# A change to a kernel

A Trainium2 kernel in raw Bass. Each change is traced through the code before it is run; then its result is given, and at the end why.

## The inputs

From the reference program:

~~~python
D_MODEL = 1024
BATCH = 1
SEQ = 1024
DEPTH = 1
DEC_BATCH = 8
DEC_SEQ = 8
PAST_LEN = 8192
PAGE_SIZE = 128
EPS = 1e-6
CONV_W = 4
LRU_WIDTH = D_MODEL
LRU_BLOCKS = 16
LRU_BLOCK = LRU_WIDTH // LRU_BLOCKS
LRU_C = 8.0
GLA_HEADS = 4
GLA_DK = D_MODEL // (2 * GLA_HEADS)
GLA_DV = D_MODEL // GLA_HEADS
GLA_RANK = 16
GLA_TAU = 16.0
GLA_CHUNK = 64
SSD_HEADS = 16
SSD_HEADDIM = D_MODEL // SSD_HEADS
SSD_WIDTH = SSD_HEADS * SSD_HEADDIM
SSD_GROUPS = 2
SSD_STATE = 64
SSD_CHUNK = 64
SSD_CONV_CH = SSD_WIDTH + 2 * SSD_GROUPS * SSD_STATE
MEM_TOKENS = 256
XA_HEADS = 4
XA_HD = D_MODEL // XA_HEADS
D_FF = 256 * (-(-(8 * D_MODEL) // (3 * 256)))
N_BRANCH = 3
IN_SIZES = (LRU_WIDTH, LRU_WIDTH,
            GLA_HEADS * GLA_DK, GLA_HEADS * GLA_DK, GLA_HEADS * GLA_DV, GLA_HEADS * GLA_DV, GLA_RANK,
            SSD_WIDTH, SSD_CONV_CH, SSD_HEADS,
            N_BRANCH * D_MODEL)
N_IN = sum(IN_SIZES)
kernel_name = 'hybrid_lru_gla_ssd_decoder_step'
~~~

The reference program's inputs, by name, type and shape:

~~~text
x_prompt: float32 [1, 1024, 1024]
x_sample: float32 [8, 8, 1024]
mem_prompt: float32 [1, 256, 1024]
state_lru_h: float32 [1, 8, 1024]
state_lru_conv: float32 [1, 8, 3, 1024]
state_gla_S: float32 [1, 8, 4, 128, 256]
state_ssd_h: float32 [1, 8, 16, 64, 64]
state_ssd_conv: float32 [1, 8, 3, 1280]
cache_mem_k: float32 [1, 8, 256, 4, 256]
cache_mem_v: float32 [1, 8, 256, 4, 256]
norm_mix: float32 [1, 1024]
w_in: float32 [1, 1024, 10528]
lru_conv_w: float32 [1, 4, 1024]
lru_conv_b: float32 [1, 1024]
lru_wa: float32 [1, 16, 64, 64]
lru_ba: float32 [1, 1024]
lru_wx: float32 [1, 16, 64, 64]
lru_bx: float32 [1, 1024]
lru_lambda: float32 [1, 1024]
w_lru_out: float32 [1, 1024, 1024]
gla_w_alpha: float32 [1, 16, 512]
gla_b_alpha: float32 [1, 512]
gla_norm: float32 [1, 256]
w_gla_out: float32 [1, 1024, 1024]
ssd_conv_w: float32 [1, 4, 1280]
ssd_conv_b: float32 [1, 1280]
ssd_dt_bias: float32 [1, 16]
ssd_a_log: float32 [1, 16]
ssd_d: float32 [1, 16]
ssd_norm: float32 [1, 1024]
w_ssd_out: float32 [1, 1024, 1024]
w_mix_out: float32 [1, 1024, 1024]
norm_xattn: float32 [1, 1024]
norm_mem: float32 [1, 1024]
w_xq: float32 [1, 1024, 1024]
w_xk: float32 [1, 1024, 1024]
w_xv: float32 [1, 1024, 1024]
w_xo: float32 [1, 1024, 1024]
norm_ffn: float32 [1, 1024]
w_ffn_gate: float32 [1, 1024, 2816]
w_ffn_up: float32 [1, 1024, 2816]
w_ffn_down: float32 [1, 2816, 1024]
norm_final: float32 [1024]
~~~

## The kernel

This version passes the check below. Parts that the changes do not touch are left out, as marked.

~~~python
from contextlib import ExitStack
import concourse.bass as bass
from concourse import mybir
F32 = mybir.dt.float32
F32R = mybir.dt.float32r
ALU = mybir.AluOpType
ACT = mybir.ActivationFunctionType
AX_X = mybir.AxisListType.X
P = 128
D = 1024
DT = D // P
LP = 1024
NB = 8
LS = 8
TS = NB * LS
T = LP + TS
TT = LP // P
GROUPS = [(0, 384), (384, 384), (768, 320)]
# ... lines 19 to 25 left out
M = 256
XH, XD = 4, 256
PAIRS = NB // 2
MEM_JOBS = [(kind, t) for kind in ("mk", "mv") for t in range(DT)]
MEM_BEHIND = [f"ob2_{t}" for t in range(2, DT - 1)] + [f"mx{t}" for t in range(DT)] + [f"xq{t}" for t in range(1, 4)]
MEM_JOB = dict(zip(MEM_BEHIND, MEM_JOBS))
FF = 2816
FT = FF // P
FC = FT // 2
# ... lines 35 to 40 stand in the diff
R_NMIX, R_NX, R_NFFN, R_NFIN, R_NMEM, R_NSSD, R_GLA, NROW = 40, 41, 42, 43, 44, 45, 46, 47
Q_CONV, Q_CW, Q_CB, QROW = 0, 24, 28, 29
def gap_parts(b, tiles, gaps):
    parts, steps = {}, 3 * DT
    todo = [(t, g) for t in tiles for g in range(len(GROUPS))]
    at = 0
    for gap, n in gaps:
        parts[gap] = []
        while n:
            m = min(n, steps - at)
            parts[gap].append((f"og{b}_{todo[0][0]}", *todo[0], at, at + m))
            at, n = at + m, n - m
            if at == steps:
                at = 0
# ... lines 55 to 78 left out
def plan():
# ... lines 80 to 85 left out
        for name, t, g, first, end in GAPS[key]:
# ... lines 87 to 92 left out
    def use(tiles, *names, n=len(GROUPS)):
        for name in names:
            banks(name, n)
        if len(tiles) == 2 and len(w) % SLOTS == SLOTS - 1:
            tiles = tiles[::-1]
        w.extend((*tile, f"{names[-1]}:{n - 1}") for tile in tiles)
# ... lines 99 to 190 left out
    for c in range(TT):
# ... lines 192 to 200 left out
        if 1 <= c <= PAIRS:
            banks(f"so{c - 1}", 1)
# ... lines 203 to 216 stand in the diff
            jobs.append(f"fd{FC - 1}_{t}:{g}")
# ... lines 218 to 222 left out
WLIST, JOBS = plan()
RING = 6
JOB, _uses, _turn = {}, [0] * RING, 0
for _name in JOBS:
    _bank = OWN_BANK.get(_name, _turn)
    if _name not in OWN_BANK:
        _turn = (_turn + 1) % RING
    JOB[_name] = (_bank, _uses[_bank])
    _uses[_bank] += 1
# ... lines 232 to 237 stand in the diff
    I, O = ins, outs
    ctx = ExitStack()
    with ctx:
        def sb(name, shape, dt=F32):
            return ctx.enter_context(nc.sbuf_tensor(name, shape, dt))
        def sem(name):
            return ctx.enter_context(nc.semaphore(name))
# ... lines 245 to 251 stand in the diff
        Hh = at("Hh", [P, DT, T], F32R, 0)
        Hl = at("Hl", [P, DT, T], F32R, HALF)
        Yh = at("Yh", [P, DT, T], F32R, 2 * HALF)
# ... lines 255 to 260 stand in the diff
        MNl = at("MNl", [P, DT, M], F32R, 4 * HALF - 4 * DT * M)
        MAh = at("MAh", [P, DT, M], F32R, 4 * (DT - 2) * T)
        MAl = at("MAl", [P, DT, M], F32R, HALF + 4 * (DT - 2) * T)
        Q = at("Q", [P, DT, T], F32, 3 * HALF)
        Fh = at("Fh", [P, 2, 2, T], F32R, 3 * HALF)
        Fl = at("Fl", [P, 2, 2, T], F32R, 3 * HALF + 16 * T)
        Wh = at("Wh", [P, SLOTS, DT, P], F32R, 4 * HALF + 4 * SLOTS * DT * P)
        Wr = at("Wr", [P, SLOTS, DT, P], F32, 4 * HALF)
        Wl = at("Wl", [P, SLOTS, DT, P], F32R, 4 * HALF)
        WK = sb("WK", [P, 8 * WT])
# ... lines 271 to 279 left out
        YT = sb("YT", [P, T // 2])
        rmask = YT[:].bitcast(mybir.dt.bfloat16)
        PV = sb("PV", [P, DT, NROW])
# ... lines 283 to 288 left out
        NSC = sb("NSC", [P, DT])
# ... lines 290 to 292 left out
        def wk(i, n=WT, off=0):
            return WK[:, i * WT + off:i * WT + off + n]
        PS = ctx.enter_context(nc.psum_tensor("PS", [P, RING, 512], F32))
# ... lines 296 to 341 left out
        KVh = at("KVh", [P, DT, T], F32, 0)
        KVl = at("KVl", [P, DT, T], F32, HALF)
# ... lines 344 to 353 left out
        for _which, _b, _i, _ in KV_LOADS:
            _loads[_i] += 1
            KV_AT[_which, _b] = (_i, 32 * _loads[_i])
        def KV(i):
            col = M * (1 + i // 2)
# ... lines 359 to 366 left out
            return wk(c % 2, D).rearrange("p (k t) -> p k t", k=DT)
# ... lines 368 to 377 stand in the diff
            return wk(1)[:, 0:T] if t % 2 == 0 else YA[:, min(t + 2, DT - 1)]
# ... lines 379 to 390 left out
        ps_ready = [sem(f"ps_ready{i}") for i in range(RING)]
        ps_free = [sem(f"ps_free{i}") for i in range(RING)]
        w_loaded = [sem(f"w_loaded{i}") for i in range(SLOTS)]
        w_split = sem("w_split")
        w_hi = sem("w_hi")
# ... lines 396 to 400 left out
        stored = sem("stored")
        pack_cols = sem("pack_cols")
# ... lines 403 to 408 stand in the diff
        def read(eng, name):
            i, n = JOB[name]
            eng.wait_ge(ps_free[i], n + 1)
        def free_bank(eng, name):
            i, n = JOB[name]
            if n:
                eng.wait_ge(ps_free[i], n)
        def branch_done(eng, b):
            if b == 0:
                eng.wait_ge(S("y_lo"), DT)
            elif b == 1:
                eng.wait_ge(S("gy_lo"), GH)
# ... lines 421 to 426 left out
        def gate_stored(eng, b, t):
# ... lines 428 to 430 left out
            for i in range(2):
                eng.wait_ge(S(f"m_put{i}"), 16 * (GATE_PUTS[2] + (3 * t + 4 - i) // 2))
        def gla_state_in(eng, h, b):
            eng.wait_ge(S(f"sb_in{b % 4}"), 16 * (h * 2 + b // 4 + 1))
        def bank(name):
            return PS[:, JOB[name][0]]
        def done(ins, name):
            ins.then_inc(ps_ready[JOB[name][0]], 1)
        def freed(ins, name):
            ins.then_inc(ps_free[JOB[name][0]], 1)
        n_stores = [0]
        sems = {}
        def S(name):
# ... lines 444 to 449 stand in the diff
            return ap.unsqueeze(2).broadcast_to([ap.shape[0], ap.shape[1], n])
# ... lines 451 to 454 left out
        def _(sp):
            src = {"in": "w_in", "lru_out": "w_lru_out", "gla_out": "w_gla_out", "ssd_out": "w_ssd_out",
                   "mix": "w_mix_out", "xk": "w_xk", "xv": "w_xv", "xq": "w_xq", "xo": "w_xo",
                   "fg": "w_ffn_gate", "fu": "w_ffn_up"}
            def first_vectors():
                sp.wait_ge(packs_zero, 2)
                for row, name, n in ((R_CW, "lru_conv_w", CW), (R_CB, "lru_conv_b", 1), (R_BA, "lru_ba", 1),
# ... lines 462 to 464 left out
                    src = I[name][0] if n > 1 else I[name]
# ... lines 466 to 481 left out
                for c in range(3, TT + 1):
                    sp.wait_ge(S("x_scaled"), c - 2)
                    sp.dma_start(XS(c)[0:P if c < TT else TS], x_rows(c)).then_inc(S(f"x_in{c % 3}"), 16)
            def load_caches():
                ready(sp, f"xq{DT - 1}:2")
                for which, b, i, free in KV_LOADS:
                    if free:
                        ready(sp, free)
# ... lines 490 to 499 stand in the diff
                    ready(sp, f"sw{PAIRS - 1}:0")
                if kind == "fd":
                    c, half = col
                    tile = I["w_ffn_down"][0, 2 * c * P:(2 * c + 2) * P, half * 512:half * 512 + 512]
                    dst = Wr[:, n % SLOTS].rearrange("p (k a) m -> p k (a m)", k=2)
                    sp.dma_start(dst, tile.rearrange("(k p) m -> p k m", p=P)).then_inc(w_loaded[n % SLOTS], 16)
                elif kind == "lowdt":
                    for i, start in enumerate((C_LOW, C_DT)):
                        tile = I["w_in"][0, :, start:start + 64]
                        ins = sp.dma_start(Wr[:, n % SLOTS, :, 64 * i:64 * i + 64], tile.rearrange("(k p) m -> p k m", p=P))
                        ins.then_inc(w_loaded[n % SLOTS] if i else S("dt_in"), 16)
# ... lines 511 to 516 stand in the diff
                read(sp, f"yt{c}:1")
                sp.dma_start(y, Out(c)).then_inc(S("out"), 16)
            sp.wait_ge(S("out"), 16 * (TT + 1))
        @block.gpsimd
        def _(pool):
            chain = [0]
            def link(ins):
                chain[0] += 1
                ins.then_inc(masks, 1)
                pool.wait_ge(masks, chain[0])
# ... lines 527 to 553 left out
            splits = [0]
            def split_to(end):
                for n in range(splits[0], min(end, NW)):
# ... lines 557 to 564 stand in the diff
            split_to(FIRST_W["in", C_Z + 7 * P] + 1 + SLOTS)
            def weight_x(q, part=None):
                c, g = divmod(q, 2)
# ... lines 568 to 598 left out
            split_to(w0 + DT)
            pool.wait_ge(S("wx2"), 2)
            weight_x(q, "skip")
# ... lines 602 to 607 stand in the diff
            def project_group(name, w, g, Rh, Rl, last=True):
                t0, n = GROUPS[g]
# ... lines 610 to 617 left out
            def fill(gap):
                for name, t, g, first, end in GAPS[gap]:
# ... lines 620 to 624 left out
                    for s in range(first, end):
                        L, R = ((Wh, Hh), (Wh, Hl), (Wl, Hh))[s % 3]
# ... lines 627 to 630 left out
            def project(name, w, Rh, Rl):
                pe.wait_ge(w_split, w + 1)
                for g in range(len(GROUPS)):
                    project_group(name, w, g, Rh, Rl)
            def project_by_tile(names, w, by_tile, between={}):
                pe.wait_ge(w_split, w + 2)
                for name in names:
                    for g in range(len(GROUPS)):
                        free_bank(pe, f"{name}:{g}")
                for k in range(DT):
                    if k in between:
                        between[k]()
                    pe.wait_ge(S(by_tile[0]), by_tile[1] + k + 1)
                    for j, name in enumerate(names):
                        for i, (L, R) in enumerate(((Wh, Hh), (Wh, Hl), (Wl, Hh))):
                            for g, (t0, n) in enumerate(GROUPS):
                                mm = pe.matmul(bank(f"{name}:{g}")[:, 0:n], L[:, (w + j) % SLOTS, k, :],
                                               R[:, k, t0:t0 + n], start=(k == 0 and i == 0),
                                               stop=(k == DT - 1 and i == 2))
                                if k == DT - 1 and i == 2:
                                    done(mm, f"{name}:{g}")
# ... lines 652 to 680 left out
            def turn(out, in_, n):
                return pe.transpose(out, in_, ident[0:n, 0:n])
# ... lines 683 to 774 left out
            for h in range(GH):
                A = [YA[:, i] for i in (2 * h, 2 * h + 1, DT + 2 * h, DT + 2 * h + 1)]
# ... lines 777 to 1064 left out
                if t in (1, 3):
                    turn_kv(f"kt{t // 2}", KT_m[:, 2 * t - 2:2 * t + 2], f"mk{2 * t + 1}")
# ... lines 1067 to 1073 stand in the diff
                        .then_inc(S("nrm_mm"), 1)
            project_by_tile(("xq0", "xq1"), FIRST_W["xq", 0], ("nrm_lo", 0),
                            {3: lambda: sum_norm(0, (0, 1)), 5: lambda: sum_norm(0, (2,))})
# ... lines 1077 to 1168 left out
            for c in range(TT):
# ... lines 1170 to 1184 left out
                if 1 <= c <= PAIRS:
                    turn_sample_out(c - 1)
# ... lines 1187 to 1200 stand in the diff
                        mm = pe.matmul(bank(f"{name}:{g}")[:, 0:n], lhsT, R[:, e % 2, k, t0:t0 + n],
                                       start=(k == 0 and i == 0), stop=(k == 1 and i == 2))
                done(mm, f"{name}:{g}")
            def turn_result(c):
                n = P if c < TT else TS
                name = f"yt{c}"
                read(pe, f"fd{FC - 1}_{DT - 1}:{c // 3}")
# ... lines 1208 to 1229 stand in the diff
                    if (g, t) in LAST:
# ... lines 1231 to 1234 left out
        def _(act):
            chain = [0]
            def link(ins):
                chain[0] += 1
                ins.then_inc(act_chain, 1)
                act.wait_ge(act_chain, chain[0])
# ... lines 1241 to 1455 left out
            for h in range(GH):
                A = [YA[:, i] for i in (2 * h, 2 * h + 1, DT + 2 * h, DT + 2 * h + 1)]
# ... lines 1458 to 1762 left out
            def square(i, k):
                if k >= 3:
                    act.wait_ge(S("nrm_sum"), NSUM * i + k - 2)
                if k < DT - 1:
                    act.activation(wk(4 + k % 2)[:, 0:T] if k else SQ[i], X[:, k], ACT.Square).then_inc(S("nrm_sq"), 1)
                    return
                for t0, n in GROUPS:
                    act.activation(wk(4 + k % 2)[:, t0:t0 + n], X[:, k, t0:t0 + n], ACT.Square).then_inc(S("nrm_sq"), 1)
            def roots(i):
                for part, (t0, n) in enumerate(SUM_GROUPS):
                    act.wait_ge(S("nrm_mm"), 3 * i + part + 1)
                    act.activation(SQ[i][:, t0:t0 + n], PM[:, part % 2, 0:n], ACT.Sqrt, bias=EPSC[:], scale=1.0 / D)\
                        .then_inc(S("nrm_std"), 1)
            def hi_scaled(k, row):
                act.activation(Hh[:, k], X[:, k], ACT.Copy, scale=PV[:, k, row:row + 1]).then_inc(S("nrm_hi"), 1)
# ... lines 1778 to 1851 left out
            def sample_probs(j):
# ... lines 1853 to 1855 left out
                for i in range(2):
                    col = 4 * (j % 2) + i
# ... lines 1858 to 1877 left out
            for c in range(TT):
# ... lines 1879 to 1888 left out
                if c < PAIRS:
# ... lines 1890 to 1920 stand in the diff
                ready(act, f"yt{c}:1")
# ... lines 1922 to 1924 left out
                act.activation(st, st, ACT.Sqrt, bias=EPSC[0:n], scale=1.0 / D).then_inc(S("nrm_std"), 1)
            act.wait_ge(stored, 16 * n_stores[0])
        @block.vector
        def _(dve):
            chain = [0]
            def link(ins):
                chain[0] += 1
                ins.then_inc(dve_chain, 1)
                dve.wait_ge(dve_chain, chain[0])
            def stt(out, in0, scalar, in1, op0, op1):
                return dve.scalar_tensor_tensor(out=out, in0=in0, scalar=scalar, in1=in1, op0=op0, op1=op1)
            MUL, ADD, SUB = ALU.mult, ALU.add, ALU.subtract
            def lo_sum(t):
                dve.wait_ge(S("mi_hi"), t + 1)
                dve.tensor_tensor(Hl[:, t], wk(4 + t % 2)[:, 0:T], Hh[:, t].bitcast(F32), SUB).then_inc(S("mi_lo"), 1)
# ... lines 1940 to 2050 left out
            A, TZ, TI, GP, U = (wk(i)[:, 0:T] for i in (2, 3, 4, 6, 7))
# ... lines 2052 to 2096 left out
            for h in range(GH):
                A = [YA[:, i] for i in (2 * h, 2 * h + 1, DT + 2 * h, DT + 2 * h + 1)]
# ... lines 2099 to 2391 left out
            def add_square(i, k):
                if k >= 2:
                    dve.wait_ge(S("nrm_sum"), NSUM * i + k - 1)
                if k < DT - 1:
                    dve.wait_ge(S("nrm_sq"), NSQ * i + k + 1)
                    dve.tensor_tensor(SQ[i], SQ[i], wk(4 + k % 2)[:, 0:T], ADD).then_inc(S("nrm_sum"), 1)
                    return
                for g, (t0, n) in enumerate(GROUPS):
# ... lines 2400 to 2409 stand in the diff
            for k in range(1, DT):
                add_square(0, k)
# ... lines 2412 to 2430 left out
                dve.tensor_scalar(mx, mx, -(XD ** -0.5), None, MUL).then_inc(S("x_max"), 1)
# ... lines 2432 to 2438 left out
                dve.tensor_tensor(p, p, bc(sums, M), MUL).then_inc(S("x_p"), 1)
# ... lines 2440 to 2459 left out
                dve.tensor_scalar(mx, mx, -(XD ** -0.5), None, MUL).then_inc(S("sp_max"), 1)
# ... lines 2461 to 2465 left out
                dve.tensor_tensor(p, p, bc(sums, M), MUL).then_inc(S("sp_p"), 1)
# ... lines 2467 to 2472 left out
            def sample_outputs(j):
                name = f"sw{j}:0"
                dve.wait_ge(S("so_hi"), j + 1)
                for i in range(2):
                    b = 2 * j + i
                    hi, lo = (A[:, :, LP + LS * b:LP + LS * b + LS].rearrange("p (h k) t -> p h k t", h=XH)
# ... lines 2479 to 2485 left out
            for c in range(TT):
# ... lines 2487 to 2497 left out
                if c < PAIRS:
                    sample_maxima(c)
# ... lines 2500 to 2542 stand in the diff
                st = ST[0:n, c:c + 1]
                link(dve.reciprocal(st, st))
# ... lines 2545 to 2550 left out
            for g, (t0, n) in enumerate(GROUPS):
# ... lines 2552 to 2558 stand in the diff
                    if (g, t) in LAST:
# ... lines 2560 to 2582 left out
    ins = {name: nc.dram_tensor(f"in_{name}", arrays[f"in_{name}"].shape, F32, kind="ExternalInput").ap()
           for name in _INS}
# ... lines 2585 to 2588 left out
~~~

## The check

Each version is built for the chip and then run in the instruction-level simulator with its race detector on. The run must end, and the outputs must be finite and agree with the reference within bounds. A version can fail by a data race, a semaphore race, a deadlock, NaN or inf, wrong values, a read of memory that it has not written, or a refusal by the build. The simulator fills memory that was never written with NaN and refuses most reads of bytes that still belong to an earlier tile.

## Change 1, to the kernel above

~~~diff
--- before.py
+++ after.py
@@ -35,6 +35,13 @@
 WT = 1152
 SLOTS = 3
 GELU_C = 0.7978845608028654
+TH = T // 2
+KH = DT // 2
+UNITS = 2 * FC
+PRODUCTS = ("A11", "A12", "S2", "S1", "S4", "S3", "A22")
+NP = len(PRODUCTS)
+WSLOTS = 6
+XO_ORDER = [t for k in range(KH) for t in (k, k + KH)]
 C_LX, C_LG, C_Q, C_K, C_V, C_R, C_LOW = 0, 1024, 2048, 2560, 3072, 4096, 5120
 C_Z, C_XBC, C_DT, C_GATE = 5136, 6160, 7440, 7456
 R_CONV, R_H0, R_CW, R_CB, R_BA, R_BX, R_LAM = 0, 24, 32, 36, 37, 38, 39
@@ -203,14 +210,14 @@
         banks(f"xv{c}", 2)
         if 1 <= c <= PAIRS:
             banks(f"sw{c - 1}", 1)
-    for t in range(DT):
+    for t in XO_ORDER:
         use([("xo", t * P)], f"xo{t}")
-    for c in range(FC + 1):
-        for i in range(2 if c < FC else 0):
-            use([("fg", (2 * c + i) * P)], f"fg{c}_{i}")
-            use([("fu", (2 * c + i) * P)], f"fu{c}_{i}")
-        for i in range(2 if 0 < c < FC else 0):
-            use([("fd", (c - 1, i))], *(f"fd{c - 1}_{t}" for t in range(4 * i, 4 * i + 4)))
+    for u in range(UNITS):
+        for i in range(2):
+            w.append((("fg", "fu")[u % 2], (u // 2 + FC * i) * P, 2 * u + i + 1))
+    for c in range(FC - 1):
+        for i in range(2):
+            use([("fd", (c, i))], *(f"fd{c}_{t}" for t in range(4 * i, 4 * i + 4)))
     w.extend((("fd", (FC - 1, i), f"fd{FC - 1}_{4 * i + 3}:2") for i in range(2)))
     for g in range(len(GROUPS)):
         for t in range(DT):
@@ -232,6 +239,7 @@
 STEP = {name: n + 1 for n, name in enumerate(("eps", "sc", "nb", "dt_raw", "dt_done", "h_zero", "dab", "cz"))}
 STEP |= {name: n + 1 for n, name in enumerate(("lam_exp", "dt_exp", "yi", "mem_std"))}
 FIRST_W = {}
+W_UNITS = len(WLIST) - 2 * UNITS - 2 * FC
 for _n, _tile in enumerate(WLIST):
     FIRST_W.setdefault(_tile[:2], _n)
 def build(nc, ins, outs):
@@ -245,7 +253,8 @@
         base = -(-nc.sbuf_base // 32) * 32
         NPQ = -(-CT * QROW // 8) * 8
         NSMALL = NPQ + 39 * DT + 27 * CT
-        arena = sb("arena", [P, (4 * DT * T) + 2 * SLOTS * DT * P + NSMALL + 8])
+        ARENA = 4 * (-(-((4 * DT * T) + 2 * SLOTS * DT * P + NSMALL + 8) // 8) * 8)
+        arena = sb("arena", [P, ARENA // 4])
         def at(name, shape, dt, offset):
             return nc.alloc_sbuf_tensor_at(name, shape, dt, offset=base + offset)
         HALF = 4 * DT * T
@@ -255,6 +264,14 @@
         Yl = at("Yl", [P, DT, T], F32R, 3 * HALF)
         YA = at("YA", [P, 2 * DT, T], F32, 2 * HALF)
         X = at("X", [P, DT, T], F32, 2 * HALF)
+        B11h, B11l, B21h, B21l = (at(f"b_{i}", [P, KH, TH], F32R, 3 * HALF + i * HALF // 4) for i in range(4))
+        T2h, T2l, T3h, T3l = (at(f"t_{i}", [P, KH, TH], F32R, i * HALF // 4) for i in range(4))
+        T1h, T1l, B22h, B22l = (at(f"u_{i}", [P, KH, TH], F32R, HALF + i * HALF // 4) for i in range(4))
+        T4h, T4l = (at(f"v_{i}", [P, KH, TH], F32R, 2 * HALF + i * HALF // 4) for i in range(2))
+        OPERAND = dict(zip(PRODUCTS, ((B11h, B11l), (B21h, B21l), (T2h, T2l), (T1h, T1l), (B22h, B22l), (T3h, T3l),
+                                      (T4h, T4l))))
+        X2 = at("X2", [P, DT, T], F32, HALF)
+        Wf = at("Wf", [P, 3, 2, KH, P], F32R, ARENA)
         XT = at("XT", [P, 2, TT + 1, P], F32, 3 * HALF)
         KM = at("KM", [P, 2, D], F32, 3 * HALF + 8 * (TT + 1) * P)
         MNh = at("MNh", [P, DT, M], F32R, 4 * HALF - 8 * DT * M)
@@ -368,10 +385,38 @@
         SQ = [wk(i)[:, 0:T] for i in (1, 6)]
         GAIN_OUT = wk(7, D)
         def Out(c):
-            return (KVh[:, c] if c < TT else KVl[:, 0])[0:P if c < TT else TS, 0:D]
+            return (KVh[:, c] if c < TT else X[:, 2])[0:P if c < TT else TS, 0:D]
         def turned(c):
             b = JOB[f"yt{c}:0"][0]
             return PS[0:P if c < TT else TS, b:b + 2, :]
+        def square_of(p):
+            return SQ[1] if p == 0 else WK[:, 4096 + (p + 1) % 2 * T:4096 + (p + 1) % 2 * T + T]
+        def T2r(k):
+            return (WK[:, 6272:6272 + TH], WK[:, 8000:8000 + TH], WK[:, 8000 + TH:8000 + T], YT[:])[k]
+        FTH = WK[:, 8000:8000 + T]
+        S1r, S2r = WK[:, 3072:3584], WK[:, 3584:4096]
+        def result(u):
+            if u % 2:
+                return X[:, KH:KH + 2]
+            return X[:, KH + 2:KH + 4] if u // 2 % 2 else WK[:, 4096:4096 + 2 * T].rearrange("p (n t) -> p n t", n=2)
+        def quarter(u, n, h):
+            return result(u)[:, n, h * TH:(h + 1) * TH].rearrange("p (c t) -> p c t", c=2)
+        def pair(m):
+            return PS[:, 2 * (m % 3):2 * (m % 3) + 2, 0:TH // 2]
+        def factor(m):
+            s = m % WSLOTS
+            if s < 3:
+                return (Wf[:, s, i] for i in range(2))
+            return (Wh[:, (W_UNITS + s) % SLOTS, KH * i:KH * i + KH] for i in range(2))
+        def raw(u, i):
+            return Wr[:, (W_UNITS + 2 * u + i) % SLOTS]
+        def weights_in(eng, u, i):
+            n = W_UNITS + 2 * u + i
+            eng.wait_ge(w_loaded[n % SLOTS], 16 * (n // SLOTS + 1))
+        def staged(c):
+            return (X[:, KH + 2:KH + 4], X[:, 0:2])[c % 2]
+        x_mid = nc.dram_tensor("x_mid", (DT, P, T), F32, kind="Internal").ap()
+        f_scr = nc.dram_tensor("f_scr", (FT, P, T), F32, kind="Internal").ap()
         NSUM, NSQ = DT + 1, DT + 2
         SUM_GROUPS = [(0, 512), (512, 512), (1024, 64)]
         def XC(t):
@@ -403,6 +448,9 @@
         NMASK = 25
         NPACK = 17
         NW = len(WLIST)
+        BANK_LAST = [[name for name in JOBS if name[:2] == "xo" and JOB[name][0] == b][-1] for b in range(RING)]
+        def out_number(m):
+            return (NP - 1) * (m // NP) + m % NP
         def ready(eng, name):
             i, n = JOB[name]
             eng.wait_ge(ps_ready[i], n + 1)
@@ -444,6 +492,22 @@
             if name not in sems:
                 sems[name] = sem(name)
             return sems[name]
+        LATE = {"op_hi": ("nrm_hi", DT),
+                "op_lo": ("nrm_lo", DT),
+                "op_raw": ("x_max", TT),
+                "y_sc": ("sp_max", PAIRS),
+                "s_add": ("x_p", TT),
+                "wc": ("sp_e", PAIRS),
+                "raw_free": ("sp_p", PAIRS),
+                "wp_done": ("kb_s", NB),
+                "p1_copy": ("so_hi", PAIRS),
+                "wp_out": ("mi_lo", DT),
+                "f_z": ("mi_hi", DT),
+                "f_b": ("xo_hi", 2 * TT)}
+        def S_late(name):
+            return S(LATE[name][0])
+        def wait_late(eng, name, n):
+            eng.wait_ge(S_late(name), LATE[name][1] + n)
         def seqs(ap):
             return ap[:, LP:T].rearrange("p (b l) -> p b l", b=NB)
         def bc(ap, n):
@@ -490,10 +554,14 @@
                     for m in range(2):
                         sp.dma_start(KV(i)[:, XH * m:XH * m + XH], I[f"cache_mem_{which}"][0, b, m * P:(m + 1) * P])\
                             .then_inc(S(f"kv_in{i}"), 16)
+            def load_features(c):
+                sp.dma_start(staged(c), f_scr[2 * c:2 * c + 2].rearrange("n p t -> p n t")).then_inc(S(f"f_in{c % 2}"), 16)
             for n, (kind, col, _) in enumerate(WLIST):
                 if n == SLOTS:
                     first_vectors()
-                if n >= SLOTS:
+                if n >= SLOTS and W_UNITS <= n - SLOTS < W_UNITS + 2 * UNITS:
+                    wait_late(sp, "raw_free", WLIST[n - SLOTS][2])
+                elif n >= SLOTS:
                     ready(sp, WLIST[n - SLOTS][2])
                 if kind == "xo" and col == 0:
                     load_caches()
@@ -511,6 +579,27 @@
                 else:
                     tile = I[src[kind]][0, :, col:col + P]
                     sp.dma_start(Wr[:, n % SLOTS], tile.rearrange("(k p) m -> p k m", p=P)).then_inc(w_loaded[n % SLOTS], 16)
+                if kind == "fd" and col == (0, 0):
+                    for i in range(2):
+                        sp.wait_ge(S(f"f_put{i}"), 16 * (FC - 1))
+                    load_features(0)
+                elif kind == "fd" and col == (1, 0):
+                    wait_late(sp, "wp_done", NP * (UNITS - 1) + 5)
+                    for i in range(2):
+                        sp.wait_ge(S(f"x_put{i}"), 16 * KH)
+                    for t in range(DT):
+                        if t >= 2:
+                            sp.wait_ge(S(f"x_back{t % 2}"), 16 * (t // 2))
+                        sp.dma_start(X2[:, t], x_mid[t]).then_inc(S(f"x_back{t % 2}"), 16)
+                    wait_late(sp, "wp_done", NP * UNITS)
+                    load_features(1)
+                elif kind == "fd" and col[1] == 1 and col[0] < FC - 2:
+                    c = col[0] + 2
+                    if 2 * c + 1 >= FC - 1:
+                        for i in range(2):
+                            sp.wait_ge(S(f"f_put{i}"), 16 * FC)
+                    sp.wait_ge(S("f_lo"), 2 * c - 2)
+                    load_features(c)
             for c in range(TT + 1):
                 y = O["y_prompt"][0, c * P:(c + 1) * P] if c < TT else O["y_sample"].rearrange("b l f -> (b l) f")
                 read(sp, f"yt{c}:0")
@@ -557,8 +646,10 @@
                     pool.wait_ge(w_loaded[n % SLOTS], 16 * (n // SLOTS + 1))
                     if WLIST[n][0] == "lowdt":
                         pool.wait_ge(S("dt_in"), 16)
+                    if WLIST[n][0] == "fd" and WLIST[n][1][0] < 2:
+                        wait_late(pool, "wp_done", NP * (UNITS - 1) + 4)
                     pool.tensor_copy(Wh[:, n % SLOTS], Wr[:, n % SLOTS]).then_inc(w_hi, 1)
-                    pool.wait_ge(w_hi, n + 1)
+                    pool.wait_ge(w_hi, n + 1 + (NP * UNITS - 2 * UNITS if WLIST[n][0] == "fd" else 0))
                     pool.tensor_tensor(Wl[:, n % SLOTS], Wr[:, n % SLOTS], Wh[:, n % SLOTS].bitcast(F32),
                                        ALU.subtract).then_inc(w_split, 1)
                 splits[0] = max(splits[0], end)
@@ -602,6 +693,31 @@
             pool.wait_ge(S("si_mm"), NB)
             read(pool, f"ub{NB - 1}")
             weight_x(q + 1, "skip")
+            split_to(W_UNITS)
+            pool.wait_ge(S("nrm_sq"), NSQ + 1)
+            for m in range(NP * UNITS):
+                u, i = divmod(m, NP)
+                first, second = raw(u, 0), raw(u, 1)
+                of = {"A11": first[:, 0:KH], "A12": first[:, KH:DT], "A22": second[:, KH:DT], "S3": second[:, 0:KH],
+                      "S4": first[:, KH:DT], "S1": S1r.rearrange("p (k m) -> p k m", k=KH),
+                      "S2": S2r.rearrange("p (k m) -> p k m", k=KH)}[PRODUCTS[i]]
+                if PRODUCTS[i][0] == "S":
+                    wait_late(pool, "s_add", 4 * u + int(PRODUCTS[i][1]))
+                else:
+                    weights_in(pool, u, 1 if PRODUCTS[i] == "A22" else 0)
+                if m >= WSLOTS:
+                    wait_late(pool, "wp_done", m - WSLOTS + 1)
+                elif m >= 3:
+                    ready(pool, f"xo{XO_ORDER[DT - SLOTS + m - 3]}:2")
+                hi, lo = factor(m)
+                pool.tensor_copy(hi, of).then_inc(w_hi, 1)
+                pool.wait_ge(w_hi, W_UNITS + m + 1)
+                ins = pool.tensor_tensor(lo, of, hi.bitcast(F32), ALU.subtract)
+                ins.then_inc(S_late("wc"), 1)
+                if PRODUCTS[i] in ("S4", "A22"):
+                    wait_late(pool, "wc", m + 1)
+                    pool.sem_inc(S_late("raw_free"), 1)
+            splits[0] += 2 * UNITS
             split_to(NW)
         @block.tensor
         def _(pe):
@@ -1067,7 +1183,7 @@
             def sum_norm(i, parts):
                 for part in parts:
                     t0, n = SUM_GROUPS[part]
-                    pe.wait_ge(S("nrm_sum"), NSUM * (i + 1))
+                    pe.wait_ge(S("nrm_sum"), NSUM + (DT - 1 if i else 0))
                     if part == 2:
                         pe.wait_ge(S("nrm_std"), 3 * i + 1)
                     pe.matmul(PM[:, part % 2, 0:n], ones[:], SQ[i][:, t0:t0 + n], start=True, stop=True)\
@@ -1187,14 +1303,37 @@
             for a in range(2):
                 read(pe, f"xv{TT - 1}:{a}")
             read(pe, f"sw{PAIRS - 1}:0")
-            for t in range(DT):
+            for t in XO_ORDER:
                 project(f"xo{t}", FIRST_W["xo", t * P], Hh, Hl)
+            def product(m):
+                u, i = divmod(m, NP)
+                wait_late(pe, "wc", m + 1)
+                if m < 3:
+                    for name in BANK_LAST[2 * m:2 * m + 2]:
+                        read(pe, name)
+                elif (m - 3) % NP == 0:
+                    wait_late(pe, "p1_copy", (m - 3) // NP + 1)
+                else:
+                    wait_late(pe, "wp_out", out_number(m - 3))
+                Lh, Ll = factor(m)
+                Rh, Rl = OPERAND[PRODUCTS[i]]
+                for k in range(KH):
+                    if u == 0:
+                        wait_late(pe, "op_lo", 2 * k + i + 1 if i < 2 else KH * i + k + 1)
+                    for j, (L, R) in enumerate(((Lh, Rh), (Lh, Rl), (Ll, Rh))):
+                        for c in range(2):
+                            mm = pe.matmul(pair(m)[:, c], L[:, k, :], R[:, k, c * TH // 2:(c + 1) * TH // 2],
+                                           start=(k == 0 and j == 0), stop=(k == KH - 1 and j == 2))
+                mm.then_inc(S_late("wp_done"), 1)
             def down(e, t, g):
                 name = f"fd{e}_{t}"
                 w = FIRST_W["fd", (e, t // 4)]
                 t0, n = GROUPS[g]
-                pe.wait_ge(w_split, w + 1)
+                pe.wait_ge(w_split, w + 1 - 2 * UNITS)
                 free_bank(pe, f"{name}:{g}")
+                if e == 0 and t < 2:
+                    m = max(m for m in range(NP * UNITS - 3, NP * UNITS) if m % 3 == JOB[f"{name}:{g}"][0] // 2)
+                    wait_late(pe, "wp_out", out_number(m))
                 for k in range(2):
                     for i, (L, R) in enumerate(((Wh, Fh), (Wh, Fl), (Wl, Fh))):
                         lhsT = L[:, w % SLOTS].rearrange("p (k a) m -> p k (a m)", k=2)[:, k, t % 4 * P:(t % 4 + 1) * P]
@@ -1208,22 +1347,20 @@
                 for k in range(DT):
                     if k % 4 == 0:
                         free_bank(pe, f"{name}:{k // 4}")
-                    mm = turn(bank(f"{name}:{k // 4}")[0:n, k % 4 * P:(k % 4 + 1) * P], X[:, k, c * P:c * P + n], P)
+                    mm = turn(bank(f"{name}:{k // 4}")[0:n, k % 4 * P:(k % 4 + 1) * P], X2[:, k, c * P:c * P + n], P)
                     if k % 4 == 3:
                         done(mm, f"{name}:{k // 4}")
-            for c in range(FC + 1):
-                if c < FC:
-                    if c == 0:
-                        project_by_tile(("fg0_0", "fu0_0"), FIRST_W["fg", 0], ("nrm_lo", DT),
-                                        {3: lambda: sum_norm(1, (0, 1)), 5: lambda: sum_norm(1, (2,))})
-                    for i in range(1 if c == 0 else 0, 2):
-                        for kind in ("fg", "fu"):
-                            project(f"{kind}{c}_{i}", FIRST_W[kind, (2 * c + i) * P], Hh, Hl)
-                if c:
-                    pe.wait_ge(S("f_lo"), 2 * c)
-                    for t in range(DT if c < FC else 0):
-                        for g in range(len(GROUPS)):
-                            down(c - 1, t, g)
+            for m in range(NP * UNITS):
+                product(m)
+                if m == NP:
+                    sum_norm(1, (0, 1))
+                elif m == NP + 2:
+                    sum_norm(1, (2,))
+            for c in range(FC):
+                pe.wait_ge(S("f_lo"), 2 * c + 2)
+                for t in range(DT if c < FC - 1 else 0):
+                    for g in range(len(GROUPS)):
+                        down(c, t, g)
             for g in range(len(GROUPS)):
                 for t in range(DT):
                     down(FC - 1, t, g)
@@ -1890,31 +2027,89 @@
                     sample_probs(c)
                 if 1 <= c <= PAIRS:
                     sample_outputs(c - 1)
-            for t in range(DT):
+            def weight(t):
+                return PV[:, t, R_NFFN:R_NFFN + 1]
+            def factor_hi(name, k, src, scale=1.0):
+                act.activation(OPERAND[name][0][:, k], src, ACT.Copy, scale=scale).then_inc(S_late("op_hi"), 1)
+            act.wait_ge(stored, 16 * n_stores[0])
+            for p, t in enumerate(XO_ORDER):
                 for g in range(3):
                     read(act, f"xo{t}:{g}")
-                if t < DT - 1:
-                    square(1, t)
-            for k in range(DT):
-                hi_scaled(k, R_NFFN)
-                if k == 2:
-                    square(1, DT - 1)
+                act.dma_start(x_mid[t], X[:, t]).then_inc(S(f"x_put{p % 2}"), 16)
+                if p >= 3:
+                    act.wait_ge(S("nrm_sum"), NSUM + p - 2)
+                act.activation(square_of(p), X[:, t], ACT.Square).then_inc(S("nrm_sq"), 1)
+                if p % 2:
+                    k = t - KH
+                    act.wait_ge(S("x_put0"), 16 * (k + 1))
+                    act.wait_ge(S("nrm_sq"), NSQ + p)
+                    act.activation(X[:, k], X[:, k], ACT.Copy, scale=weight(k)).then_inc(S_late("y_sc"), 1)
+                    wait_late(act, "y_sc", k + 1)
+                    factor_hi("A11", k, X[:, k, 0:TH])
+                    factor_hi("A12", k, X[:, t, 0:TH], weight(t))
+            def first_result(u):
+                wait_late(act, "wp_done", NP * u + 1)
+                j = u // 2
+                if u % 2:
+                    act.wait_ge(S("f_h"), 2 * j)
+                    wait_late(act, "op_lo", NP * KH)
+                elif j >= 2:
+                    for i in range(2):
+                        act.wait_ge(S(f"f_put{i}"), 16 * (j - 1))
+                elif j == 0:
+                    act.wait_ge(S("nrm_sum"), NSUM + DT - 2)
+                act.activation(quarter(u, 1, 0), pair(NP * u), ACT.Copy).then_inc(S_late("p1_copy"), 1)
+            def tanh_gate(j, i):
+                wait_late(act, "f_z", 2 * j + i + 1)
+                if j or i:
+                    wait_late(act, "f_b", 2 * j + i)
+                elif j == 0:
+                    wait_late(act, "op_lo", 3 * KH)
+                act.activation(FTH, result(2 * j)[:, i], ACT.Tanh, scale=0.5).then_inc(S("f_th"), 1)
+            def store_features(j):
+                for i in range(2):
+                    act.wait_ge(S("f_h"), 2 * j + i + 1)
+                    act.dma_start(f_scr[j + FC * i], result(2 * j)[:, i]).then_inc(S(f"f_put{i}"), 16)
+            def features_hi(c):
+                act.wait_ge(S(f"f_in{c % 2}"), 16 * (c // 2 + 1))
+                if c >= 2:
+                    ready(act, f"fd{c - 2}_{DT - 1}:2")
+                else:
+                    wait_late(act, "wp_done", NP * (UNITS - 1) + 2)
+                for i in range(2):
+                    act.activation(Fh[:, c % 2, i], staged(c)[:, i], ACT.Copy).then_inc(S("f_hi"), 1)
+            for k in range(KH):
+                wait_late(act, "op_raw", 4 * k + 2)
+                factor_hi("S2", k, T2r(k))
+            for k in range(KH):
+                factor_hi("S1", k, X[:, k, 0:TH])
+            first_result(0)
+            for k in range(KH):
+                factor_hi("S4", k, X[:, KH + k, TH:T], weight(KH + k))
+            wait_late(act, "op_raw", 4 * KH)
+            for k in range(KH):
+                factor_hi("S3", k, X[:, k, TH:T])
+            wait_late(act, "op_lo", (NP - 1) * KH)
+            for k in range(KH):
+                factor_hi("A22", k, X[:, KH + k, 0:TH])
+            for u in range(1, UNITS):
+                first_result(u)
+                if u == 1:
+                    roots(1)
+                elif u % 2 == 0:
+                    tanh_gate(u // 2 - 1, 0)
+                    tanh_gate(u // 2 - 1, 1)
+                else:
+                    store_features((u - 3) // 2)
+            features_hi(0)
+            tanh_gate(FC - 1, 0)
+            features_hi(1)
+            tanh_gate(FC - 1, 1)
+            store_features(FC - 1)
             act.wait_ge(stored, 16 * n_stores[0])
             act.dma_start(GAIN_OUT, I["norm_final"].unsqueeze(0).broadcast_to([P, D])).then_inc(S("gain_in"), 16)
-            roots(1)
-            for c in range(FC):
-                for i in range(2):
-                    q = 2 * c + i
-                    name = f"fg{c}_{i}"
-                    if q >= 4:
-                        act.wait_ge(S("f_lo"), q - 3)
-                    for g in range(len(GROUPS)):
-                        read(act, f"{name}:{g}")
-                    act.activation(wk(q % 4)[:, 0:T], wk(4 + q % 2)[:, 0:T], ACT.Tanh, scale=0.5).then_inc(S("f_th"), 1)
-                    act.wait_ge(S("f_h"), q + 1)
-                    if q >= 4:
-                        ready(act, f"fd{c - 2}_{DT - 1}:2")
-                    act.activation(Fh[:, c % 2, i], wk(q % 4)[:, 0:T], ACT.Copy).then_inc(S("f_hi"), 1)
+            for c in range(2, FC):
+                features_hi(c)
             for c in range(TT + 1):
                 n = P if c < TT else TS
                 ready(act, f"yt{c}:0")
@@ -2400,10 +2595,13 @@
                     dve.wait_ge(S("nrm_sq"), NSQ * i + k + g + 1)
                     dve.tensor_tensor(SQ[i][:, t0:t0 + n], SQ[i][:, t0:t0 + n], wk(4 + k % 2)[:, t0:t0 + n], ADD)\
                         .then_inc(S("nrm_sum"), 1)
+            def inverse(i, part):
+                t0, n = SUM_GROUPS[part]
+                dve.wait_ge(S("nrm_std"), 3 * i + part + 1)
+                link(dve.reciprocal(SQ[i][:, t0:t0 + n], SQ[i][:, t0:t0 + n]))
             def inverses(i):
-                for part, (t0, n) in enumerate(SUM_GROUPS):
-                    dve.wait_ge(S("nrm_std"), 3 * i + part + 1)
-                    link(dve.reciprocal(SQ[i][:, t0:t0 + n], SQ[i][:, t0:t0 + n]))
+                for part in range(len(SUM_GROUPS)):
+                    inverse(i, part)
             def lo_scaled(i, k, row):
                 dve.wait_ge(S("nrm_hi"), DT * i + k + 1)
                 stt(Hl[:, k], X[:, k], PV[:, k, row:row + 1], Hh[:, k].bitcast(F32), MUL, SUB).then_inc(S("nrm_lo"), 1)
@@ -2500,43 +2698,168 @@
                     sample_probs(c)
                 if 1 <= c <= PAIRS:
                     sample_outputs(c - 1)
-            def add_to_x(name, t):
+            def add_to_x(name, t, X=X):
                 for g, (t0, n) in enumerate(GROUPS):
                     ready(dve, f"{name}:{g}")
                     freed(dve.tensor_tensor(X[:, t, t0:t0 + n], X[:, t, t0:t0 + n], bank(f"{name}:{g}")[:, 0:n], ADD),
                           f"{name}:{g}")
-            for t in range(DT):
+            def weight(t):
+                return PV[:, t, R_NFFN:R_NFFN + 1]
+            def add_square_of(p):
+                dve.wait_ge(S("nrm_sq"), NSQ + p + 1)
+                if p >= 2:
+                    dve.wait_ge(S("nrm_sum"), NSUM + p - 1)
+                dve.tensor_tensor(SQ[1], SQ[1], square_of(p), ADD).then_inc(S("nrm_sum"), 1)
+            n_lo = [0]
+            def factor_lo(name, k, src, scale=None):
+                n_lo[0] += 1
+                hi, lo = OPERAND[name]
+                wait_late(dve, "op_hi", n_lo[0])
+                if scale is None:
+                    ins = dve.tensor_tensor(lo[:, k], src, hi[:, k].bitcast(F32), SUB)
+                else:
+                    ins = stt(lo[:, k], src, scale, hi[:, k].bitcast(F32), MUL, SUB)
+                ins.then_inc(S_late("op_lo"), 1)
+            def inputs_lo(k):
+                wait_late(dve, "y_sc", k + 1)
+                factor_lo("A11", k, X[:, k, 0:TH])
+                factor_lo("A12", k, X[:, KH + k, 0:TH], weight(KH + k))
+            n_raw = [0]
+            def made(ins):
+                n_raw[0] += 1
+                ins.then_inc(S_late("op_raw"), 1)
+                wait_late(dve, "op_raw", n_raw[0])
+            def first_sums(k):
+                wait_late(dve, "op_lo", 2 * k + 2)
+                made(dve.tensor_tensor(X[:, k, 0:TH], X[:, k, TH:T], X[:, k, 0:TH], SUB))
+                made(stt(T2r(k), X[:, KH + k, TH:T], weight(KH + k), X[:, k, 0:TH], MUL, SUB))
+            def second_sums(k):
+                dve.wait_ge(S("x_put1"), 16 * (k + 1))
+                made(stt(X[:, k, TH:T], X[:, KH + k, TH:T], weight(KH + k), X[:, k, TH:T], MUL, SUB))
+                made(stt(X[:, KH + k, 0:TH], X[:, KH + k, 0:TH], weight(KH + k), T2r(k), MUL, SUB))
+            n_add = [0]
+            def weight_sums(u, *which):
+                def summed(ins):
+                    n_add[0] += 1
+                    ins.then_inc(S_late("s_add"), 1)
+                    wait_late(dve, "s_add", n_add[0])
+                def flat(ap):
+                    return ap.rearrange("p k m -> p (k m)")
+                first, second = raw(u, 0), raw(u, 1)
+                for s in which:
+                    if s == 1:
+                        weights_in(dve, u, 0)
+                        weights_in(dve, u, 1)
+                        if u:
+                            wait_late(dve, "wc", NP * (u - 1) + 4)
+                        summed(dve.tensor_tensor(S1r, flat(second[:, 0:KH]), flat(second[:, KH:DT]), ADD))
+                    elif s == 2:
+                        summed(dve.tensor_tensor(S2r, S1r, flat(first[:, 0:KH]), SUB))
+                    elif s == 3:
+                        summed(dve.tensor_tensor(flat(second[:, 0:KH]), flat(first[:, 0:KH]), flat(second[:, 0:KH]), SUB))
+                    else:
+                        wait_late(dve, "wc", NP * u + 2)
+                        summed(dve.tensor_tensor(flat(first[:, KH:DT]), flat(first[:, KH:DT]), S2r, SUB))
+            def take(u, i):
+                m = NP * u + i
+                C11, C12, C21, C22 = (quarter(u, n, h) for n in range(2) for h in range(2))
+                wait_late(dve, "wp_done", m + 1)
+                if i == 1:
+                    wait_late(dve, "p1_copy", u + 1)
+                else:
+                    wait_late(dve, "wp_out", out_number(m) - 1)
+                if PRODUCTS[i] == "A12":
+                    ins = dve.tensor_tensor(C11, C21, pair(m), ADD)
+                elif PRODUCTS[i] == "S2":
+                    ins = dve.tensor_tensor(C21, C21, pair(m), ADD)
+                elif PRODUCTS[i] == "S1":
+                    ins = dve.tensor_tensor(C22, C21, pair(m), ADD)
+                elif PRODUCTS[i] == "S4":
+                    ins = dve.tensor_tensor(C12, C22, pair(m), ADD)
+                elif PRODUCTS[i] == "S3":
+                    link(dve.tensor_tensor(C21, C21, pair(m), ADD))
+                    ins = dve.tensor_tensor(C22, C22, pair(m), ADD)
+                else:
+                    ins = dve.tensor_tensor(C21, C21, pair(m), ADD)
+                ins.then_inc(S_late("wp_out"), 1)
+            def feature_step(j, i, step):
+                z, up = result(2 * j)[:, i], result(2 * j + 1)[:, i]
+                q = 2 * j + i
+                if step == 0:
+                    wait_late(dve, "wp_out", (NP - 1) * (2 * j + 2))
+                    dve.tensor_tensor(z, z, SQ[1], MUL).then_inc(S_late("f_z"), 1)
+                elif step == 1:
+                    dve.wait_ge(S("f_th"), q + 1)
+                    stt(z, FTH, 1.0, z, ADD, MUL).then_inc(S_late("f_b"), 1)
+                elif step == 2:
+                    wait_late(dve, "f_b", q + 1)
+                    link(stt(z, z, 0.5, up, MUL, MUL))
+                else:
+                    dve.tensor_tensor(z, z, SQ[1], MUL).then_inc(S("f_h"), 1)
+            def features_lo(c):
+                for i in range(2):
+                    dve.wait_ge(S("f_hi"), 2 * c + i + 1)
+                    dve.tensor_tensor(Fl[:, c % 2, i], staged(c)[:, i], Fh[:, c % 2, i].bitcast(F32), SUB)\
+                        .then_inc(S("f_lo"), 1)
+            for p, t in enumerate(XO_ORDER):
+                if p == DT - 1:
+                    weight_sums(0, 1, 2, 3, 4)
                 add_to_x(f"xo{t}", t)
-                if t >= 2:
-                    add_square(1, t - 1)
-            for k in range(DT):
-                lo_scaled(1, k, R_NFFN)
-                if k == 2:
-                    add_square(1, DT - 1)
-            inverses(1)
-            for c in range(FC + 1):
-                for i in range(2 if c < FC else 0):
-                    q = 2 * c + i
-                    h = wk(q % 4)[:, 0:T]
-                    z = wk(4 + q % 2)[:, 0:T]
-                    for g, (t0, n) in enumerate(GROUPS):
-                        name = f"fg{c}_{i}:{g}"
-                        ready(dve, name)
-                        freed(dve.tensor_tensor(z[:, t0:t0 + n], bank(name)[:, 0:n], SQ[1][:, t0:t0 + n], MUL), name)
-                    dve.wait_ge(S("f_th"), q + 1)
-                    link(stt(h, h, 1.0, z, ADD, MUL))
-                    for g, (t0, n) in enumerate(GROUPS):
-                        name = f"fu{c}_{i}:{g}"
-                        ready(dve, name)
-                        freed(stt(h[:, t0:t0 + n], h[:, t0:t0 + n], 0.5, bank(name)[:, 0:n], MUL, MUL), name)
-                    for g in range(3):
-                        read(dve, f"fu{c}_{i}:{g}")
-                    dve.tensor_tensor(h, h, SQ[1], MUL).then_inc(S("f_h"), 1)
-                    dve.wait_ge(S("f_hi"), q + 1)
-                    dve.tensor_tensor(Fl[:, c % 2, i], h, Fh[:, c % 2, i].bitcast(F32), SUB).then_inc(S("f_lo"), 1)
-                if 0 < c < FC:
-                    for t in range(DT):
-                        add_to_x(f"fd{c - 1}_{t}", t)
+                if p >= 2:
+                    add_square_of(p - 1)
+                if p % 2 == 0 and p:
+                    k = t - 1
+                    inputs_lo(k)
+                    first_sums(k)
+                    second_sums(k)
+            inputs_lo(KH - 1)
+            first_sums(KH - 1)
+            for k in range(KH):
+                factor_lo("S2", k, T2r(k))
+            add_square_of(DT - 1)
+            dve.wait_ge(S("nrm_sum"), NSUM + DT - 1)
+            take(0, 1)
+            for k in range(KH):
+                factor_lo("S1", k, X[:, k, 0:TH])
+            take(0, 2)
+            second_sums(KH - 1)
+            for k in range(KH):
+                factor_lo("S4", k, X[:, KH + k, TH:T], weight(KH + k))
+            take(0, 3)
+            for k in range(KH):
+                factor_lo("S3", k, X[:, k, TH:T])
+            take(0, 4)
+            for k in range(KH):
+                factor_lo("A22", k, X[:, KH + k, 0:TH])
+            weight_sums(1, 1, 2)
+            take(0, 5)
+            weight_sums(1, 3, 4)
+            take(0, 6)
+            STEPS = {0: [(0, 0)], 1: [(1, 0)], 2: [(0, 1)], 3: [(0, 2)], 4: [(0, 3), (1, 1)], 5: [(1, 2)], 6: [(1, 3)]}
+            for u in range(1, UNITS):
+                for i in range(NP):
+                    if i:
+                        take(u, i)
+                    if u % 2 == 0:
+                        for step in STEPS[i]:
+                            feature_step(u // 2 - 1, *step)
+                    if u + 1 < UNITS:
+                        weight_sums(u + 1, *{1: (1, 2), 2: (3,), 4: (4,)}.get(i, ()))
+                    if u == 1 and i in (3, 4, 5):
+                        inverse(1, i - 3)
+                    if u == UNITS - 1 and i == 4:
+                        features_lo(0)
+            for c in range(FC - 1):
+                for t in range(DT):
+                    if c == 0:
+                        dve.wait_ge(S(f"x_back{t % 2}"), 16 * (t // 2 + 1))
+                    add_to_x(f"fd{c}_{t}", t, X2)
+                    if c == 0 and t % 2 == 0:
+                        feature_step(FC - 1, *((0, 0), (1, 0), (0, 1), (0, 2))[t // 2])
+                    if c == 1 and t % 2 == 0:
+                        feature_step(FC - 1, *((0, 3), (1, 1), (1, 2), (1, 3))[t // 2])
+                    if t == (DT - 2 if c == 0 else 3):
+                        features_lo(c + 1)
             def scale_result(c):
                 n = P if c < TT else TS
                 dve.wait_ge(S("nrm_std"), 6 + c + 1)
@@ -2552,7 +2875,7 @@
                 for t in range(DT):
                     name = f"fd{FC - 1}_{t}:{g}"
                     ready(dve, name)
-                    freed(dve.tensor_tensor(X[:, t, t0:t0 + n], X[:, t, t0:t0 + n], bank(name)[:, 0:n], ADD), name)
+                    freed(dve.tensor_tensor(X2[:, t, t0:t0 + n], X2[:, t, t0:t0 + n], bank(name)[:, 0:n], ADD), name)
                     if late is not None and (g, t - 1) in LAST:
                         scale_result(late)
                         late = None
~~~

### Trace

1. Hunks in order.
   - Constants: TH=544, KH=4, UNITS=22, NP=7, WSLOTS=6, `XO_ORDER`=0,4,1,5,2,6,3,7.
   - Plan: xo reordered; 44 unit tiles with integer tags; fd entries moved behind them. `W_UNITS` added.
   - Arena rounded to 32 bytes; operand views, `X2`, and `Wf` at offset ARENA.
   - Helpers: WK slices, `factor`, `raw`, `staged`, DRAM scratch `x_mid` and `f_scr`.
   - `LATE`: old semaphores reused with a base count.
   - SP: `raw_free` waits, `X2` reload, feature loads.
   - Pool: a factor loop of 154 products, then fd splits.
   - PE: `product`, a new `down`, transposes from `X2`.
   - ACT and DVE: operand splits, Winograd sums, feature steps, a new fd tail.

2. Algebra. Is the seven-product scheme right? `take` gives C11=P1+P2, C21=P1+S2·T2, C22=C21+S1·T1, and C12=C22+S4·B22. Then S3·T3 is added to C21 and C22, and A22·T4 to C21. `second_sums` makes T4 as B21−T2, the negated Winograd form, so adding is right. The weight sums are S1=A21+A22, S2=S1−A11, S3=A11−A21, S4=A12−S2. The algebra closes.

3. Space. ARENA depends on CT, whose line is left out, but its rounding to 32 bytes puts `Wf` on WK if WK follows directly. `Wf` takes 3·2·4·128=3072 floats, WK[0:3072]. `S1r` and `S2r` take 3072:4096, the even result 4096:6272, T2r(0) 6272:6816, SQ[1] 6912:8000, and FTH 8000:9088, which also holds T2r(1) and T2r(2). WK has 9216. These are disjoint except for T2r against FTH, and `tanh_gate(0, 0)` waits `op_lo` 12, when the S2 operands have been split. Closed.

4. Norm counts. Squares alternate between two buffers, and at p=3 ACT waits NSUM+1, the add of p=1. Seven adds give NSUM+7, which `sum_norm(1, …)` awaits. `first_result(0)` overwrites the buffer of p=6 after NSUM+6, and `take(0,1)` follows NSUM+7. Closed.

5. PSUM. `product(m)` uses banks 2(m%3) and the next. For m<3 it reads the frees of the last xo jobs. Later it waits `p1_copy` or `wp_out` for m−3, and `out_number` gives 6u+i, matching the takes. The first six fd jobs wait the take of 151, 152 or 153 by bank pair. No two engines meet in a bank on these lines.

6. x_put1: can p=1 and p=3 be in flight together, so that a wait is met by mixed increments? ACT at p=3 needs xo5 freed by DVE, and DVE at p=2 ran `second_sums(0)` with `x_put1` ≥16 first. Closed. For f_put, `first_result(2j+2)` awaits 16·j before store j for j=1 to 9, and before store 10 `features_hi(0)` awaits the load that SP issues after `f_put` 160. Closed.

7. Raw tiles. fd(0,0) is n=W_UNITS+44 and waits tag 42, A22 of u=20. fd(0,1) is n=W_UNITS+45 and waits tag 43, S4 of u=21. fd(1,0) waits tag 44. Raw slots agree modulo 3: raw(21,0) is offset 42, the slot of fd(0,1). By `s_add` 4u+4 and the wc wait its readers have finished. For Wr this closes.

8. Wh is a separate buffer that now also holds factors: `return (Wh[:, (W_UNITS + s) % SLOTS, ...])` for s=3,4,5. Does the fd split wait for the last factor there? The final products are m=147…153, with m%6 = 3,4,5,0,1,2,3. So product 153 (u=21, A22) has its factor in Wh slot W_UNITS%3. fd(0,0) writes Wh slot (W_UNITS+44)%3=(W_UNITS+2)%3, last used by m=149. fd(0,1) writes slot (W_UNITS+45)%3=W_UNITS%3, the slot of m=153.

9. The guard is `wait_late(pool, "wp_done", NP * (UNITS - 1) + 4)`, a count of 151, which covers m=0…150. Product 153 needs 154. Does anything else order the write? `w_loaded` for n=45 needs SP past tag 43 and `f_put` at 160. Tag 43 comes from wc of m=151. `f_put` 160 needs the features of j=9, finished with u=20's takes, and ACT past `first_result(21)`, which awaits `wp_done` 148. Pool's factor 153 waits only `wp_done` 148. The `w_hi` wait is Pool's own. None of these follows product 153.

10. So Pool's `tensor_copy(Wh[:, n % SLOTS], Wr[...])` for fd(0,1) may run while PE reads `L[:, k, :]` of product 153. The overview in the Trainium skill says the engines run in parallel and synchronise only through semaphores, so issue time gives no cover. The window is also not narrow: between `wp_done` 151 and the write stands one fd split on Pool (a copy and a subtract of 1024 columns), while PE still has three products of 24 matmuls each, held by `wp_out`. The unordered pair is in the code on every schedule.

11. Fh and Fl. Fh[:,0] and Fh[:,1] lie on B11h and B11l, and Fl on B21h and B21l. `features_hi(0)` waits product 2 of u=21, so this closes. `X2` lies on T1 and B22, and its reload waits product 5. `staged(1)` is X[:,0:2] on T4 and waits all 154. Closed.

12. DVE and ACT tail. ACT runs `store_features(FC - 1)` before `features_hi(2)`. The store with i=1 waits `f_h` 2·10+2=22. DVE gives 21 at c=1, t=0 by step (0,3), and 22 at c=1, t=6 by step (1,3). Is anything on DVE before t=6 in need of ACT?

13. It is: `if t == (DT - 2 if c == 0 else 3): features_lo(c + 1)`. At c=1, t=3 this is `features_lo(2)`, which waits `f_hi` ≥5. `features_hi(0)` and `features_hi(1)` give 4, and the fifth comes from `features_hi(2)`, behind the store that waits for t=6. DVE and ACT wait on each other for ever. This is a second fault, and it is also certain.

14. Is c=0 clean? `features_lo(1)` at t=6 needs `features_hi(1)`, which needs `tanh_gate(10,0)` with `f_z` 21 from t=0, and SP's load after `wp_done` 154. All are reached. The hang therefore begins only in the second fd group, after fd(0,1) has been split and its eight tiles multiplied.

15. Weighing. The Wh overwrite comes with the split of fd(0,1), at the end of unit 21. The cycle of steps 12 and 13 begins a whole fd group later. Both hold on every schedule, and a detector that runs along meets the unordered Pool write against PE's read first. The forecast is a data race on Wh slot W_UNITS%3, with the ACT–DVE deadlock as the alternative if the run is judged by its end. Bases in `LATE` rest on left-out lines and do not change this.

Verdict before the run: it fails with a data race (chance of passing: 3 in 100).

### Result

The version failed with a data race.

~~~text
RaceCondition: Single-core race (core 0)
WRITE(Wh_80) without proper synchronization with prior op READ(Wh_80) which is PE instruction #15579, but this WRITE is only synchronized with PE instructions through #15527.
Prior Instruction I-20028 :  PE Matmult out=[dt.float32@PS_set+512:[[3072, 128], [1, 272]]] in=[dt.float32r@v_1_68_set+272:[[2176, 128], [1, 272]], dt.float32r@Wh_80_set:[[3072, 128], [1, 128]]] start_tensor_calc=False stop_tensor_calc=False tile_size=(128, 128) tile_position=(0, 0) 
Current Instruction I-2313 :  PL TensorCopy wait:S[kb_s]>=159 out=[dt.float32r@Wh_80_set:[[3072, 128], [1, 1024]]] in=[dt.float32@Wr_81_set:[[3072, 128], [1, 1024]]]  update:S[w_hi]++1
~~~

## Trying a fix

Steps 8 to 10 found it: PE #15579 reads product 153's factor at `Wh_80` offset 0, while Pool's copy waits `kb_s` 159, count 151, hence #15527. `fd(0,1)` must wait for 154 products. Steps 12 and 13 give a separate ACT–DVE cycle, also mended.

~~~diff
--- before.py
+++ after.py
@@ -648,5 +648,5 @@
                         pool.wait_ge(S("dt_in"), 16)
                     if WLIST[n][0] == "fd" and WLIST[n][1][0] < 2:
-                        wait_late(pool, "wp_done", NP * (UNITS - 1) + 4)
+                        wait_late(pool, "wp_done", NP * (UNITS - 1) + (4 if WLIST[n][1] == (0, 0) else NP))
                     pool.tensor_copy(Wh[:, n % SLOTS], Wr[:, n % SLOTS]).then_inc(w_hi, 1)
                     pool.wait_ge(w_hi, n + 1 + (NP * UNITS - 2 * UNITS if WLIST[n][0] == "fd" else 0))
@@ -2859,5 +2859,5 @@
                     if c == 1 and t % 2 == 0:
                         feature_step(FC - 1, *((0, 3), (1, 1), (1, 2), (1, 3))[t // 2])
-                    if t == (DT - 2 if c == 0 else 3):
+                    if t == (DT - 2 if c < 2 else 3):
                         features_lo(c + 1)
             def scale_result(c):
~~~

The copy for `fd(0,1)` now follows all 154 products, none of which needs an fd split. At c=1, `feature_step` brings `f_h` to 22 before `features_lo(2)`, so ACT can finish its store and reach `features_hi(2)`. PE asks for `f_lo` 6 only after group 1, so no new cycle appears. The remaining risk is a fault in the down projection or final norm, which the first run never reached and which partly rests on left-out lines. Chance of passing: 83 in 100.

The patched version passed the check.

The run confirms that both edits together close the race and let every engine finish; neither edit was run alone, nor the version on a chip. The wait for product 153 is one that the slot needs, so the first edit cures. It gives up the overlap of the split of `fd(0,1)` with the last products, and `features_lo(2)` moves from t=3 to t=6. ACT could instead call `features_hi(2)` before `store_features(FC - 1)`.

## Why change 1 failed

A buffer's writer must wait for its last reader: the Trainium skill's overview says that engines run in parallel and synchronise only through semaphores. Before the change `w_loaded` protected the slot, since SP first did `ready` on the job three tiles back, which PE signals; `raw_free` follows only Pool's split. On a chip too, product 153 could use wrong weights. For the cycle, the rule is that no engine may wait for work that another engine has queued behind a wait which only the first engine's own later instructions can meet.

The trace in hindsight. The forecast of a data race was right. Step 9 decided it, with the slot arithmetic of step 8.

One slip: step 14 says that fd(0,1) is split "and its eight tiles multiplied"; `range(4 * i, 4 * i + 4)` gives it four, t=4 to 7.

The second fault, of steps 12 and 13, follows from the printed code, but no run showed it: the first run stopped at the race, and the patched version mends both at once.

Step 3 leaned on where the allocator puts WK, as its "if WK follows directly" says, and step 15 on the left-out lines that the bases in `LATE` count. The message bears out the base 8 of `kb_s`.

To carry over. When a buffer guarded by its old user's completion is given extra users, recompute, slot by slot, the last reader before each write, and check that some wait ordered before the write reaches that reader rather than only some earlier product.
